# A change to a kernel

A Trainium2 kernel in raw Bass. Each change is traced through the code before it is run; then its result is given, and at the end why.

## The inputs

From the reference program:

~~~python
D_MODEL = 2048
BATCH = 1
SEQ = 256
DEPTH = 2
GRID_W = 64
CTX_LEN = 256
Q_BLOCK = 128
ROPE_THETA = 10000.0
EPS = 1e-6
ALPHA = (2 * DEPTH) ** 0.25
BETA = (8 * DEPTH) ** -0.25
N_EVEN = (DEPTH + 1) // 2
N_ODD = DEPTH // 2
CONV_WIDTH = D_MODEL // 2
CONV_SIZE = 3
MLA_HEADS = D_MODEL // 256
MLA_Q_RANK = 512
MLA_KV_RANK = 512
MLA_NOPE = 128
MLA_ROPE = 64
MLA_V = 128
MIX_EVEN = CONV_WIDTH + MLA_HEADS * MLA_V
EVEN_IN = 3 * CONV_WIDTH + MLA_Q_RANK + MLA_KV_RANK + MLA_ROPE + MIX_EVEN
GQA_HEAD_DIM = 128
GQA_HEADS = D_MODEL // GQA_HEAD_DIM
GQA_KV_HEADS = GQA_HEADS // 4
GQA_GROUP = GQA_HEADS // GQA_KV_HEADS
MIX_ODD = GQA_HEADS * GQA_HEAD_DIM
ODD_IN = MIX_ODD + 2 * GQA_KV_HEADS * GQA_HEAD_DIM + MIX_ODD
DEPTH_2 = 1
W_BRANCH = D_MODEL // 2
N_BRANCH = 3
NA_HEADS = 16
NA_HEAD_DIM = W_BRANCH // NA_HEADS
NA_WIN_H = 8
NA_WIN_W = 16
POOL_WINDOWS = (2, 4, 8, 16)
POOL_GROUPS = len(POOL_WINDOWS)
POOL_GROUP_DIM = W_BRANCH // POOL_GROUPS
RWKV_LORA = 64
def setup_inputs(seed=0):
    out = dict(first_inputs(seed))
    for name, value in second_inputs(seed + 1).items():
        if name != "x":
            out[name + "_2"] = value
    return out
def setup_inputs(seed=0):
    import zlib
    import numpy as np
    out = dict(_drawn_inputs(seed))
    spreads = {}
    factors = {'ctx': 8.0,
     'c_ctx': 4.717,
     'b_mod': 8.0,
     'a_q_norm': 8.0,
     'a_w_qb': 8.0,
     'a_kv_norm': 8.0,
     'a_w_kvb': 4.69,
     'c_w_in': 3.213,
     'c_q_norm': 8.0,
     'c_k_norm': 8.0,
     'c_w_out': 3.177,
     'norm_g_2': 3.87,
     'b_mod_2': 3.977,
     'na_rpb_2': 200.0,
     'pool_scale_2': 14.931,
     'rw_w2_2': 8.0,
     'rw_k_k_2': 128.843,
     'rw_k_a_2': 4.744,
     'rw_lnx_g_2': 64.0,
     'rw_lnx_b_2': 200.0}
    for name, (base, spread) in spreads.items():
        noise = np.random.default_rng([zlib.crc32(name.encode()), seed]).standard_normal(out[name].shape)
        drawn = base * np.exp(spread * noise) if base else spread * noise
        out[name] = jnp.asarray(drawn.astype(out[name].dtype))
    for name, factor in factors.items():
        out[name] = (out[name] * factor).astype(out[name].dtype)
    return out
~~~

## The kernel

This version passes the check below. Parts that the changes do not touch are left out, as marked.

~~~python
import math
from contextlib import ExitStack
import concourse.bass as bass
from concourse import mybir
F32 = mybir.dt.float32
ALU = mybir.AluOpType
ACT = mybir.ActivationFunctionType
AX = mybir.AxisListType.X
ds = bass.ds
P = 128
D = 2048
SEQ = 256
W = D // 2
KD = D // P
NCH = 512
# ... lines 16 to 25 left out
W_CHUNK = 64
HG = 4
N_LEVELS = 5
def padded_row(tb):
    return (tb // 2) * (SEQ + 2) + 1 + (tb % 2) * P
def all_dma(eng, pairs, sem):
# ... lines 32 to 34 left out
def seed(eng, *sems):
    for sem in sems:
        eng.sem_inc(sem, 1)
def wait(eng, sem, count):
    eng.wait_ge(sem, count + 1)
def gemm(nc, name, act_tile, KT, segments, kmap="kp", side=None):
# ... lines 41 to 43 left out
    with ExitStack() as st:
        wbuf = [st.enter_context(nc.sbuf_tensor(f"{name}_w{s}", [P, KT, NCH], F32)) for s in range(2)]
        stage = [st.enter_context(nc.sbuf_tensor(f"{name}_o{s}", [P, 4, NCH], F32)) for s in range(2)]
        ps = [st.enter_context(nc.psum_tensor(f"{name}_ps{s}", [P, 4, NCH], F32)) for s in range(2)]
# ... lines 48 to 56 left out
        def walk(eng, piece):
            uses, tiles, g = [0, 0], [0, 0], 0
            for seg in segments:
# ... lines 60 to 62 left out
                pairs = full // 2 if full >= 4 else 0
# ... lines 64 to 116 left out
def turn(nc, name, ident, tiles, width, out, norm=False, scale=None, shift=None):
# ... lines 118 to 121 left out
    with ExitStack() as st:
# ... lines 123 to 126 left out
        stat = st.enter_context(nc.sbuf_tensor(f"{name}_stat", [P, 4], F32))
        ps = [st.enter_context(nc.psum_tensor(f"{name}_ps{s}", [P, NCH], F32)) for s in range(4)]
        loaded = [nc.alloc_semaphore(f"{name}_loaded{s}") for s in range(2)]
        read_out = [nc.alloc_semaphore(f"{name}_read_out{s}") for s in range(2)]
        ready, turned, squared, rooted = [nc.alloc_semaphore(f"{name}_{s}")
# ... lines 132 to 143 left out
        def evict(eng, n, tb, part):
            for b in range(part, NB, 2):
                eng.wait_ge(turned, NB * n + b + 1)
# ... lines 147 to 155 left out
                last.then_inc(read_out[part], 1)
        @block.sync
        def _(sp):
            for n, tb, terms, s, loads, count in plan:
                if n >= 2:
                    sp.wait_ge(turned, NB * (n - 1))
                all_dma(sp, loads, loaded[s])
        @block.vector
        def _(v):
            for n, tb, terms, s, loads, count in plan:
# ... lines 166 to 173 left out
                if norm:
# ... lines 175 to 178 left out
                    v.tensor_scalar(stat[:, 1:2], stat[:, 0:1], 1.0 / width, EPS,
                                    ALU.mult, ALU.add).then_inc(squared, 1)
# ... lines 181 to 185 left out
                v.sem_inc(ready, 1)
# ... lines 187 to 195 left out
        def _(pe):
            per = [(NB + 1) // 2, NB // 2]
            for n, tb, terms, s, loads, count in plan:
                pe.wait_ge(ready, n + 1)
                for b in range(NB):
# ... lines 201 to 205 left out
                    mm.then_inc(turned, 1)
def columns(nc, name, ident, jobs):
    with ExitStack() as st:
# ... lines 209 to 211 left out
        ps = [st.enter_context(nc.psum_tensor(f"{name}_ps{n}", [P, P], F32)) for n in range(len(jobs))]
        loaded, added, turned = [nc.alloc_semaphore(f"{name}_{s}")
# ... lines 214 to 225 left out
        def _(v):
# ... lines 227 to 231 left out
            v.sem_inc(added, 1)
            for n, (rows, plus, o) in enumerate(jobs):
                v.wait_ge(turned, n + 1)
                v.tensor_copy(o, ps[n][:, :R[n]])
        @block.tensor
        def _(pe):
            pe.wait_ge(added, 1)
            for n in range(len(jobs)):
                pe.transpose(ps[n][:, :R[n]], a[n][:, :], ident[:R[n], :R[n]]).then_inc(turned, 1)
def add_and_norm(nc, name, tiles, gates, gain, bias, alpha, layer_norm):
    NG = len(gates)
    with ExitStack() as st:
# ... lines 244 to 247 left out
        stat = st.enter_context(nc.sbuf_tensor(f"{name}_stat", [P, 8], F32))
        vec_loaded, squared, rooted, normed = [nc.alloc_semaphore(f"{name}_{s}")
                                               for s in ("vec_loaded", "squared", "rooted", "normed")]
        loaded = [nc.alloc_semaphore(f"{name}_loaded{s}") for s in range(2)]
# ... lines 252 to 265 left out
        def _(v):
# ... lines 267 to 270 left out
            for n, (x, y, dst, g) in enumerate(tiles):
# ... lines 272 to 285 left out
                v.tensor_scalar(stat[:, 3:4], stat[:, 2:3], 1.0 / D, EPS, ALU.mult, ALU.add).then_inc(squared, 1)
# ... lines 287 to 303 left out
def rotate_heads(nc, name, items, cos_sin, gains=None):
# ... lines 305 to 307 left out
    def make(st):
# ... lines 309 to 312 left out
        stat = st.enter_context(nc.sbuf_tensor(f"{name}_stat", [P, 4, hmax], F32))
        half = st.enter_context(nc.sbuf_tensor(f"{name}_half", [P, hmax], F32))
        tables, squared, rooted, done, half_made = [nc.alloc_semaphore(f"{name}_{s}")
                                                    for s in ("tables", "squared", "rooted", "done", "half_made")]
        loaded = [nc.alloc_semaphore(f"{name}_loaded{s}") for s in range(2)]
# ... lines 318 to 322 left out
        def gpsimd_program(pool):
# ... lines 324 to 327 left out
            if gains:
                pool.memset(half[:, :], 0.5).then_inc(half_made, 1)
                pool.wait_ge(half_made, 1)
            for n, (arr, H, _d, tb, gl) in enumerate(items):
                if gains:
                    pool.wait_ge(squared, n + 1)
                    pool.tensor_tensor(stat[:, 2, :H], stat[:, 1, :H], half[:, :H], ALU.pow).then_inc(rooted, 1)
# ... lines 335 to 339 left out
        def vector_program(v):
            v.wait_ge(tables, 16 * n_tables)
            for n, (arr, H, _d, tb, gl) in enumerate(items):
# ... lines 343 to 345 left out
                if gains:
# ... lines 347 to 350 left out
                    v.tensor_scalar(stat[:, 1, :H], stat[:, 0, :H], 1.0 / d, EPS, ALU.mult, ALU.add).then_inc(squared, 1)
# ... lines 352 to 373 left out
                v.sem_inc(done, 1)
# ... lines 375 to 382 left out
def attention(nc, name, ident, loops, heads, q_tiles, parts, q_src, k_src, v_src, dv, out,
# ... lines 384 to 396 left out
    with ExitStack() as st:
        def sb(n, shape):
            return st.enter_context(nc.sbuf_tensor(f"{name}_{n}", shape, F32))
# ... lines 400 to 403 left out
        mk = sb("mask", [P, q_tiles, 2 * P]) if bias else None
# ... lines 405 to 409 left out
        ps = [st.enter_context(nc.psum_tensor(f"{name}_ps{b}", [P, NCH], F32)) for b in range(8)]
# ... lines 411 to 432 left out
        def _(sp):
            seed(sp, qk_loaded, v_loaded, bias_loaded, mask_loaded, transposed, t_copied, scored, maxed, exped,
                 p_turned, p_copied, summed, scaled, out_free)
            if bias:
                sp.dma_start(mk[:, :, :], mask.rearrange("(t p) k -> p t k", p=P)).then_inc(mask_loaded, 16)
# ... lines 438 to 447 left out
        def _(pe):
            def body(o, i, it):
                wait(pe, qk_loaded, it * n_qk + n_qk)
                wait(pe, p_copied, it * UN)
                pe.sem_inc(fence, 1)
# ... lines 453 to 538 left out
        def _(pool):
            def body(o, i, it):
# ... lines 541 to 544 left out
                pool.sem_inc(out_free, 1)
            bodies(pool, body)
def short_conv(nc, name, proj, conv_w, out):
    def make(st):
# ... lines 549 to 553 left out
        loaded = [nc.alloc_semaphore(f"{name}_loaded{s}") for s in range(2)]
# ... lines 555 to 587 left out
def partial_mods(nc, name, cond, jobs):
    pairs = 3 * D // NCH // 2
    def make(st):
        wbuf = [st.enter_context(nc.sbuf_tensor(f"{name}_w{s}", [P, KD, NCH], F32)) for s in range(2)]
        acc = [st.enter_context(nc.sbuf_tensor(f"{name}_acc{s}", [P, 2, NCH], F32)) for s in range(2)]
        loaded, ready, acc_stored, acc_free = [[nc.alloc_semaphore(f"{name}_{n}{s}") for s in range(2)]
                                               for n in ("loaded", "ready", "acc_stored", "acc_free")]
        def gpsimd_program(pool):
# ... lines 596 to 599 left out
            for j, (w, cset, out) in enumerate(jobs):
                def body(i, more):
                    for s in range(2):
                        pool.wait_ge(ready[s], i + (j * pairs + 1))
# ... lines 604 to 607 left out
                        pool.wait_ge(acc_stored[s], i * 16 + 16 * (j * pairs + 1))
                        pool.sem_inc(acc_free[s], 1)
# ... lines 610 to 614 left out
        def vector_program(v):
            for j, (w, cset, out) in enumerate(jobs):
                with v.Fori(0, pairs) as i:
                    for s in range(2):
                        wait(v, acc_free[s], i + j * pairs)
                        v.wait_ge(loaded[s], i * 16 + 16 * (j * pairs + 1))
# ... lines 621 to 628 left out
                        v.sem_inc(ready[s], 1)
        return vector_program, gpsimd_program
    return make
def sum_mods(nc, name, jobs):
    NC = 3 * D // NCH
    with ExitStack() as st:
        ones = st.enter_context(nc.sbuf_tensor(f"{name}_ones", [P, 1], F32))
        part = [st.enter_context(nc.sbuf_tensor(f"{name}_part{s}", [P, 3 * D], F32)) for s in range(2)]
        row = [st.enter_context(nc.sbuf_tensor(f"{name}_row{s}", [1, 3 * D], F32)) for s in range(2)]
        ps = [st.enter_context(nc.psum_tensor(f"{name}_ps{b}", [1, NCH], F32)) for b in range(8)]
        made, summed, copied = [nc.alloc_semaphore(f"{name}_{s}") for s in ("made", "summed", "copied")]
        loaded, stored = [[nc.alloc_semaphore(f"{name}_{n}{s}") for s in range(2)] for n in ("loaded", "stored")]
        block = st.enter_context(nc.Block())
        @block.sync
        def _(sp):
            for n, (src, dst) in enumerate(jobs):
                if n >= 2:
                    sp.wait_ge(summed, NC * (n - 1))
                sp.dma_start(part[n % 2][:, :], src).then_inc(loaded[n % 2], 16)
# ... lines 648 to 674 left out
def pooling(nc, name, proj, mix, pool_w, pool_scale, out):
    G, GD = 4, W // 4
    with ExitStack() as st:
# ... lines 678 to 683 left out
        ps = [st.enter_context(nc.psum_tensor(f"{name}_ps{b}", [P, 2, GD], F32)) for b in range(G)]
        py = [st.enter_context(nc.psum_tensor(f"{name}_py{b}", [P, 2, GD], F32)) for b in range(G)]
        loaded, pooled, copied, mapped, scaled, stored = [
            nc.alloc_semaphore(f"{name}_{s}") for s in ("loaded", "pooled", "copied", "mapped", "scaled", "stored")]
# ... lines 688 to 725 left out
NH, HD = 16, 64
F_A, F_B, F_K, F_BH, F_KH, F_WC, F_V, F_R = range(8)
def rwkv_mix(nc, name, proj, I, rw):
    mixed, feat = rw["mixed"], rw["feat"]
    def make(st):
        def sb(n, shape):
            return st.enter_context(nc.sbuf_tensor(f"{name}_{n}", shape, F32))
        z = [sb(f"z{j}", [P, 3, W]) for j in range(3)]
        vec, kk, stat, half = sb("vec", [P, 4, W]), sb("kk", [P, W]), sb("stat", [P, 4, NH]), sb("half", [P, NH])
        vec_loaded, loaded, squared, rooted, done, stored, half_made = [nc.alloc_semaphore(f"{name}_{s}") for s in (
            "vec_loaded", "loaded", "squared", "rooted", "done", "stored", "half_made")]
        def gpsimd_program(pool):
            pool.memset(half[:, :], 0.5).then_inc(half_made, 1)
            pool.wait_ge(half_made, 1)
            n_loads = n_stores = 0
            for n in range(4):
# ... lines 742 to 749 left out
                pool.tensor_tensor(stat[:, 1, :], stat[:, 0, :], half[:, :], ALU.pow).then_inc(rooted, 1)
# ... lines 751 to 755 left out
        def vector_program(v):
            v.wait_ge(vec_loaded, 64)
            for n in range(4):
# ... lines 759 to 772 left out
                v.tensor_reduce(stat[:, 0, :], z[1][:, 1, :].rearrange("p (h c) -> p h c", h=NH), AX,
                                ALU.add).then_inc(squared, 1)
# ... lines 775 to 784 left out
def rwkv_features(nc, name, ident, proj, I, C, rw, spare):
    feat, bonus = rw["feat"], rw["bonus"]
    with ExitStack() as st:
        def sb(n, shape):
            return st.enter_context(nc.sbuf_tensor(f"{name}_{n}", shape, F32))
        vec = sb("vec", [P, 6, W])
        lora_w = sb("lora_w", [P, 2, W])
        sums = sb("sums", [P, 2, 4, P])
# ... lines 793 to 799 left out
        ps = [st.enter_context(nc.psum_tensor(f"{name}_ps{b}", [P, W], F32)) for b in range(4)]
        loaded = [nc.alloc_semaphore(f"{name}_loaded{s}") for s in range(2)]
# ... lines 802 to 830 left out
        def _(v):
            v.wait_ge(vec_loaded, n_vec)
            def add_biases(step):
# ... lines 834 to 838 left out
                v.sem_inc(pre_biased, 1)
            for n in range(4):
# ... lines 841 to 844 left out
                for d in range(2):
# ... lines 846 to 883 left out
                    v.sem_inc(feats_done, 1)
        @block.tensor
        def _(pe):
            pe.wait_ge(vec_loaded, n_vec)
            for n in range(4):
                wait_loaded(pe, n)
                pe.wait_ge(exps_ready, 2 * n)
                pe.transpose(ps[2][:, 0:P], lora[n % 2][:, :], ident).then_inc(lora_turned, 1)
# ... lines 892 to 907 left out
        def _(act):
            for n in range(4):
# ... lines 910 to 913 left out
                act.sem_inc(lora_ready, 1)
                for d in range(2):
# ... lines 916 to 920 left out
                    act.sem_inc(gates_ready, 1)
# ... lines 922 to 931 left out
                    act.sem_inc(exps_ready, 1)
        @block.gpsimd
        def _(pool):
            for n in range(4):
                rows = slice(n * P, (n + 1) * P)
                for d in range(2):
                    pool.wait_ge(feats_done, 2 * n + d + 1)
                    o = outs[d]
                    jobs = [(feat[d, f, rows, :], o[:, f, :]) for f in range(6)]
                    if n < 2:
                        jobs.append((feat[d, F_R, rows, :], o[:, 6, :]))
                        if d == 1:
                            jobs.append((bonus[rows, :], work[:, 2, :]))
                    all_dma(pool, jobs, stored[d])
            for d in range(2):
                pool.wait_ge(stored[d], n_stored(4, d))
def rwkv_scan(nc, name, ident, C, rw):
    feat, scan = rw["feat"], rw["scan"]
    GW = HG * HD
# ... lines 951 to 963 stand in the diff
        dg, m, yo = sb("dg", [P, HG, HD]), sb("m", [P, HG, HD]), sb("yo", [P, HG, HD])
        ps = [[st.enter_context(nc.psum_tensor(f"{name}_ps{d}{b}", [P, HG, P], F32)) for b in range(4)] for d in range(2)]
        tables = nc.alloc_semaphore(f"{name}_tables")
        fences = [nc.alloc_semaphore(f"{name}_fence{n}") for n in range(2)]
        raw_loaded = [[nc.alloc_semaphore(f"{name}_raw_loaded{d}{s}") for s in range(2)] for d in range(2)]
        pe_done, dve_done, act_done, pool_done, y_stored, y_free = [
            [nc.alloc_semaphore(f"{name}_{s}{d}") for d in range(2)]
            for s in ("pe_done", "dve_done", "act_done", "pool_done", "y_stored", "y_free")]
        block = st.enter_context(nc.Block())
        steps = [([2, 3, 0, 1][s], [3, 2, 1, 0][s], s >= 2) for s in range(4)]
# ... lines 974 to 982 stand in the diff
        sem_of = {"pe": pe_done, "dve": dve_done, "act": act_done, "pool": pool_done}
        total = {e: sum(len(stages(e, s[2])) for s in steps) for e in sem_of}
# ... lines 985 to 992 stand in the diff
            seed(sp, tables)
            for d in range(2):
                seed(sp, *raw_loaded[d], pe_done[d], dve_done[d], act_done[d], pool_done[d], y_free[d])
            sp.dma_start(masks[:, :, :, :], C["masks"].rearrange("d i s t -> s d i t")).then_inc(tables, 16)
            sp.dma_start(eye2[:, :], C["eye2"]).then_inc(tables, 16)
            groups = NH // HG
            def load(d, s, g):
                tf, tr, lat = steps[s]
                r = (tf, tr)[d] * P
                nf = 8 if lat else 7
                sp.dma_start(raw[s % 2][d][:, :nf, :],
                             feat[d, :nf, r:r + P, ds(g * GW, GW)].rearrange("f t c -> t f c")
                             ).then_inc(raw_loaded[d][s % 2], 16)
            def body(g, more):
                for s, to in ((0, (2, g)), (1, (3, g))) + (((2, (0, g + 1)), (3, (1, g + 1))) if more else ()):
                    for d in range(2):
                        after(sp, d, "pe", g, s, "chain2")
                        sp.sem_inc(fences[1], 1)
                        after(sp, d, "pool", g, s, "dg")
                        sp.sem_inc(fences[1], 1)
# ... lines 1013 to 1022 left out
        def _(pe):
            def head(t, h, j):
                b = 64 * (h % 2)
                return t[b:b + 64, 2 * j + h // 2, :]
            def turned(d, g, s, lat):
                loaded(pe, d, g, s)
                if s == 0:
                    wait(pe, dve_done[d], g * total["dve"])
                    wait(pe, act_done[d], g * total["act"])
                else:
                    after(pe, d, "dve", g, s - 1, "m2")
                    after(pe, d, "act", g, s - 1, "y" if steps[s - 1][2] else "outer")
                for j, f in enumerate((F_A, F_B, F_K, F_R)[:4 if lat else 3]):
                    for p in range(2):
                        mm = pe.transpose(ps[d][j // 2][:, 2 * (j % 2) + p, :], raw[s % 2][d][:, f, p * P:(p + 1) * P], ident)
                mm.then_inc(pe_done[d], 1)
# ... lines 1039 to 1060 stand in the diff
                    after(pe, d, "act", g, s, "av")
                    after(pe, d, "pool", g, s, f"lt{k}")
# ... lines 1063 to 1108 stand in the diff
                    after(pe, d, "dve", g, s, "pm" if i == 0 else "m1")
                    pe.sem_inc(fences[0], 1)
                    c = (d + i) % 2
                    a, b = slice(64 * c, 64 * c + 64), slice(64 * (1 - c), 64 * (1 - c) + 64)
                    for h in range(HG):
                        mm = pe.matmul(ps[d][0][b, h, i * HD:(i + 1) * HD], pm[d][a, h, :], m[d][a, h, :],
                                       start=True, stop=True)
                    mm.then_inc(pe_done[d], 1)
                return f
            def y(d, g, s, lat):
# ... lines 1119 to 1134 stand in the diff
            with pe.Fori(0, NH // HG) as g:
                for s, (tf, tr, lat) in enumerate(steps):
                    for stage in stages("pe", lat):
                        for d in range(2):
                            run[stage](d, g, s, lat)
        @block.vector
        def _(v):
            wait(v, tables, 32)
            def ft_(d, g, s, lat):
                after(v, d, "pe", g, s, "turned")
# ... lines 1145 to 1176 stand in the diff
            def pm_(d, g, s, lat):
                after(v, d, "pe", g, s, "outer")
                after(v, d, "pool", g, s, "dg")
                v.tensor_tensor(pm[d][:, :, :], ps[d][1][:, :, :HD], dg[d][:, :, :], ALU.add).then_inc(dve_done[d], 1)
            def m_(i):
                def f(d, g, s, lat):
                    after(v, d, "pe", g, s, f"chain{i + 1}")
                    if i == 0:
                        after(v, d, "act", g, s, "outer")
                    c = (d + i) % 2
                    b = slice(64 * (1 - c), 64 * (1 - c) + 64)
# ... lines 1188 to 1194 stand in the diff
                v.drain()
                for d in range(2):
                    v.memset(m[d][:, :, :], 0.0)
                v.drain()
                for s, (tf, tr, lat) in enumerate(steps):
                    for stage in stages("dve", lat):
                        for d in range(2):
                            run[stage](d, g, s, lat)
        @block.scalar
        def _(act):
            def copies(name_of_product, pairs):
                def f(d, g, s, lat):
                    after(act, d, "pe", g, s, name_of_product)
                    for dst, src in pairs(d, lat):
                        act.activation(dst, src, ACT.Copy)
                    act.drain()
                    act.sem_inc(act_done[d], 1)
                return f
            def y(d, g, s, lat):
                after(act, d, "pe", g, s, "y")
                wait(act, y_free[d], g * 2 + (s - 2))
# ... lines 1216 to 1228 stand in the diff
                        for d in range(2):
                            run[stage](d, g, s, lat)
# ... lines 1231 to 1237 stand in the diff
                        after(pool, d, "dve", g, s, "at")
                        pool.tensor_tensor(tm[d][:, :, :], tm[d][:, :, :], eye, ALU.add)
                        pool.tensor_tensor(tmt[d][:, :, :], tmt[d][:, :, :], eye, ALU.add).then_inc(pool_done[d], 1)
                    for k in levels:
                        for d in range(2):
                            pool.tensor_tensor(lt[d][:, k - 1, :, :], at[d][:, :, :], mask(d, FIRST + k),
                                               ALU.mult).then_inc(pool_done[d], 1)
# ... lines 1245 to 1252 stand in the diff
                            after(pool, d, "act", g, s, "y")
                            pool.dma_start(scan[d, r:r + P, ds(g * GW, GW)],
                                           yo[d][:, :, :].rearrange("p h c -> p (h c)")).then_inc(y_stored[d], 16)
                        for d in range(2):
                            pool.wait_ge(y_stored[d], g * 32 + 16 * (s - 1))
                            pool.sem_inc(y_free[d], 1)
def rwkv_readout(nc, name, rw, I, out):
    def make(st):
        def sb(n, shape):
            return [st.enter_context(nc.sbuf_tensor(f"{name}_{n}{s}", shape, F32)) for s in range(2)]
        y, y2, bo, stat = sb("y", [P, W]), sb("y2", [P, W]), sb("bonus", [P, W]), sb("stat", [P, 5, NH])
        affine = st.enter_context(nc.sbuf_tensor(f"{name}_affine", [P, 2, W], F32))
        loaded, squared, rooted, done, stored = [nc.alloc_semaphore(f"{name}_{s}") for s in (
            "loaded", "squared", "rooted", "done", "stored")]
        half = st.enter_context(nc.sbuf_tensor(f"{name}_half", [P, NH], F32))
        half_made = nc.alloc_semaphore(f"{name}_half_made")
        def gpsimd_program(pool):
            pool.memset(half[:, :], 0.5).then_inc(half_made, 1)
# ... lines 1271 to 1276 left out
            for t in range(2):
                pool.wait_ge(squared, t + 1)
                pool.tensor_tensor(stat[t][:, 3, :], stat[t][:, 2, :], half[:, :], ALU.pow).then_inc(rooted, 1)
# ... lines 1280 to 1282 left out
        def vector_program(v):
            v.wait_ge(loaded, 16 * 8)
            for t in range(2):
                yt, zt, s = y[t][:, :], y2[t][:, :], stat[t]
                y3, z3 = [a.rearrange("p (h c) -> p h c", h=NH) for a in (yt, zt)]
                v.tensor_tensor(yt, yt, zt, ALU.add)
                v.drain()
                v.tensor_reduce(s[:, 0, :], y3, AX, ALU.add)
# ... lines 1291 to 1299 left out
                v.tensor_scalar(s[:, 2, :], s[:, 0, :], 1.0 / HD, LNX_EPS, ALU.mult, ALU.add).then_inc(squared, 1)
# ... lines 1301 to 1309 left out
                v.tensor_tensor(yt, yt, bo[t][:, :], ALU.add).then_inc(done, 1)
# ... lines 1311 to 1316 left out
def build(nc, I, C, result, kind="Internal", upto=99):
# ... lines 1318 to 1343 left out
    with ExitStack() as st:
        ident_t = st.enter_context(nc.sbuf_tensor("ident", [P, P], F32))
        turned = st.enter_context(nc.sbuf_tensor("turned", [P, KD * 4 * P], F32))
# ... lines 1347 to 1349 left out
        ident = ident_t[:, :]
        def xt(T, base=0):
# ... lines 1352 to 1355 left out
        with ExitStack() as s2:
            raw = s2.enter_context(nc.sbuf_tensor("cond_raw", [P, 2, 2, KD], F32))
            zero = s2.enter_context(nc.sbuf_tensor("zero", [4, 4096], F32))
            loaded, zeroed, stored = [nc.alloc_semaphore(n) for n in ("cond_loaded", "zeroed", "zeros_stored")]
# ... lines 1360 to 1502 left out
        attention(nc, "att_h", ident, (1, 8), 2, 2, (64,),
# ... lines 1504 to 1508 left out
                  mask=C["na_mask"])
# ... lines 1510 to 1532 left out
        turn(nc, "merged", ident, [(tb, [(rows(branch[b], tb), rows(merge, tb)[:, b * D:(b + 1) * D]) for b in range(3)])
# ... lines 1534 to 1542 left out
def constants(np):
    f = np.float32
    C = {"ident": np.eye(P, dtype=f)}
    t = np.arange(SEQ)
    pos = (np.floor(t / 64).astype(f), (t % 64).astype(f))
    for d in (64, 128):
        half = d // 4
        inv = (f(10000.0) ** (-np.arange(half, dtype=f) / f(half))).astype(f)
        c, s = [], []
        for p in pos:
            ang = p[:, None] * inv[None, :]
            c += [np.cos(ang), np.cos(ang)]
            s += [-np.sin(ang), np.sin(ang)]
        C[f"rope{d}"] = np.stack([np.concatenate(c, 1), np.concatenate(s, 1)]).astype(f)
    col = t % 64
    start = np.clip(col - 8, 0, 48)
    seen = (col[None, :] >= start[:, None]) & (col[None, :] < start[:, None] + 16)
    C["na_mask"] = np.where(seen, f(0), f(NEG_INF)).astype(f)
    mix = np.zeros((4, SEQ, SEQ), np.float64)
    for g, win in enumerate((2, 4, 8, 16)):
        for q in range(SEQ):
            lo, hi = max(q - win // 2, 0), min(q + win // 2, SEQ)
            mix[g, lo:hi, q] = 1.0 / (hi - lo)
            mix[g, q, q] -= 1.0
    C["pool_mix"] = mix.astype(f)
    i = np.arange(P)
    same = (i[:, None] // W_CHUNK) == (i[None, :] // W_CHUNK)
    before, upto = i[:, None] < i[None, :], i[:, None] <= i[None, :]
# ... lines 1571 to 1583 stand in the diff
def kernel(**inputs):
    import numpy as np
    import concourse.bacc as _bacc
    from concourse.bass_utils import run_bass_kernel_spmd as _run
    nc = _bacc.Bacc("TRN2", target_bir_lowering=False, num_devices=1)
    arrays, I, C = {}, {}, {}
    for name in _INS:
        arrays[f"in_{name}"] = np.ascontiguousarray(inputs[name])
        I[name] = nc.dram_tensor(f"in_{name}", arrays[f"in_{name}"].shape, F32, kind="ExternalInput").ap()
    made = constants(np)
    rpb = np.asarray(inputs["na_rpb_2"])[0]
    t = np.arange(SEQ)
    row, col = t // 64, t % 64
    dr = row[None, :] - row[:, None] + 7
    dc = np.clip(col[None, :] - col[:, None] + 15, 0, 30)
    made["na_bias"] = np.ascontiguousarray(rpb[:, dr, dc])
    for name, a in made.items():
        arrays[f"const_{name}"] = a
        C[name] = nc.dram_tensor(f"const_{name}", a.shape, F32, kind="ExternalInput").ap()
# ... lines 1603 to 1606 left out
~~~

## The check

Each version is built for the chip and then run in the instruction-level simulator with its race detector on. The run must end, and the outputs must be finite and agree with the reference within bounds. A version can fail by a data race, a semaphore race, a deadlock, NaN or inf, wrong values, a read of memory that it has not written, or a refusal by the build. The simulator fills memory that was never written with NaN and refuses most reads of bytes that still belong to an earlier tile. The race detector takes semaphore waits and drains, with what follows from them, as order. Queue order serves between TensorE's matmuls and transposes, except in the row-tile case below; on another engine it does not order a compute instruction's write after an earlier compute instruction's read, whatever the distance. It also counts as data races, when nothing orders them, two engines on one PSUM bank and 32-partition quadrant, reads included; two matmuls from different row tiles of one tiling mode into one bank and quadrant; and two Pool instructions in which different Q7 cores both read or both write the same 16 partitions, the cores being counted from each operand's start partition. A wait on an engine's compute instruction covers its earlier compute instructions. Most reads of SBUF or PSUM bytes last written under another tensor's name are refused, padding included.

## Change 1, to the kernel above

~~~diff
--- before.py
+++ after.py
@@ -951,13 +951,13 @@
     with ExitStack() as st:
         def sb(n, shape):
             return [st.enter_context(nc.sbuf_tensor(f"{name}_{n}{d}", shape, F32)) for d in range(2)]
-        masks = st.enter_context(nc.sbuf_tensor(f"{name}_masks", [P, 2, N_LEVELS + 4, P], F32))
+        masks = st.enter_context(nc.sbuf_tensor(f"{name}_masks", [P, 2, N_LEVELS + 4, HD], F32))
         eye2 = st.enter_context(nc.sbuf_tensor(f"{name}_eye2", [P, HD], F32))
         raw = [sb(f"raw{s}_", [P, 8, GW]) for s in range(2)]
         ft = sb("ft", [P, 8, P])
-        at, akt, rbt, rkt = sb("at", [P, HG, P]), sb("akt", [P, HG, P]), sb("rbt", [P, HG, P]), sb("rkt", [P, HG, P])
-        lt = sb("lt", [P, N_LEVELS, HG, P])
-        tm, tmt, y1 = sb("tm", [P, HG, P]), sb("tmt", [P, HG, P]), sb("y1", [P, HG, P])
+        at, akt, rbt, rkt = [sb(n, [P, HG, HD]) for n in ("at", "akt", "rbt", "rkt")]
+        lt = sb("lt", [P, N_LEVELS, HG, HD])
+        tm, tmt, y1 = sb("tm", [P, HG, HD]), sb("tmt", [P, HG, HD]), sb("y1", [P, HG, HD])
         av = sb("av", [P, HG, HD])
         tz = sb("tz", [P, HG, P])
         pm, m0, q = sb("pm", [P, HG, HD]), sb("m0", [P, HG, HD]), sb("q", [P, HG, HD])
@@ -974,9 +974,9 @@
         levels = range(1, N_LEVELS + 1)
         def stages(eng, lat):
             return {
-                "pe": ["turned", "products"] + ["rb"] * lat + ["av"] + [f"{a}{k}" for k in levels for a in ("half", "level")]
+                "pe": ["turned", "products", "av"] + [f"{a}{k}" for k in levels for a in ("half", "level")]
                 + ["tz", "outer", "chain1"] + ["y"] * lat + ["chain2"],
-                "dve": ["ft", "at", "ak"] + ["rbt"] * lat + [f"level{k}" for k in levels] + ["pm", "m1", "m2"],
+                "dve": ["ft", "at", "ak"] + [f"level{k}" for k in levels] + ["pm", "m1", "m2"],
                 "act": ["ft", "av"] + [f"half{k}" for k in levels] + ["tz", "outer"] + ["y"] * lat,
                 "pool": ["eye"] + [f"lt{k}" for k in levels] + ["dg"],
             }[eng]
@@ -985,8 +985,11 @@
         def after(eng, d, who, g, s, stage):
             n = sum(len(stages(who, x[2])) for x in steps[:s]) + stages(who, steps[s][2]).index(stage) + 1
             wait(eng, sem_of[who][d], g * total[who] + n)
-        def mask(d, i, hs=HG):
-            return masks[:, d, i, :].unsqueeze(1).broadcast_to([P, hs, P])
+        def mask(d, i):
+            return masks[:, d, i, :].unsqueeze(1).broadcast_to([P, HG, HD])
+        def half_bank(d, b, o):
+            return ps[d][b][:, 2 * o:2 * o + 2, :].rearrange("p a (b c) -> p (a b) c", c=HD)
+        chunks = [slice(0, HD), slice(HD, P)]
         STRICT, UPTO, FIRST, FIRST_T = 0, 1, 2, N_LEVELS + 3
         @block.sync
         def _(sp):
@@ -1039,22 +1042,18 @@
             def products(d, g, s, lat):
                 after(pe, d, "dve", g, s, "ft")
                 after(pe, d, "act", g, s, "ft")
-                for b, o, x, y in ((2, 0, 1, 0), (2, 2, 0, 1), (0, 0, 2, 0)) + (((0, 2, 2, 3),) if lat else ()):
-                    for h in range(HG):
-                        mm = pe.matmul(ps[d][b + h % 2][:, o + h // 2, :], head(ft[d], h, x), head(ft[d], h, y),
-                                       start=True, stop=True)
-                mm.then_inc(pe_done[d], 1)
-            def rb(d, g, s, lat):
-                after(pe, d, "dve", g, s, "at")
-                for h in range(HG):
-                    mm = pe.matmul(ps[d][2 + h % 2][:, h // 2, :], head(ft[d], h, 1), head(ft[d], h, 3),
-                                   start=True, stop=True)
+                for b, o, x, y in ((2, 0, 1, 0), (2, 1, 0, 1), (0, 0, 2, 0)) + (((0, 1, 2, 3), (3, 0, 1, 3)) if lat else ()):
+                    for hp in range(0, HG, 2):
+                        for h, c in ((hp, 0), (hp + 1, 1), (hp, 1), (hp + 1, 0)):
+                            mm = pe.matmul(half_bank(d, b, o)[chunks[c], h, :], head(ft[d], h, x)[:, chunks[c]],
+                                           head(ft[d], h, y)[:, chunks[c]], start=True, stop=True)
                 mm.then_inc(pe_done[d], 1)
             def av_(d, g, s, lat):
                 after(pe, d, "dve", g, s, "ak")
                 for h in range(HG):
-                    mm = pe.matmul(ps[d][0][:, h, :HD], akt[d][:, h, :], raw[s % 2][d][:, F_V, h * HD:(h + 1) * HD],
-                                   start=True, stop=True)
+                    for c in chunks:
+                        mm = pe.matmul(half_bank(d, 0, 0)[c, h, :], akt[d][c, h, :],
+                                       raw[s % 2][d][c, F_V, h * HD:(h + 1) * HD], start=True, stop=True)
                 mm.then_inc(pe_done[d], 1)
             def half(k):
                 def f(d, g, s, lat):
@@ -1063,46 +1062,53 @@
                     if k > 1:
                         after(pe, d, "dve", g, s, f"level{k - 1}")
                     for h in range(HG):
-                        mm = pe.matmul(ps[d][0][:, h, :], lt[d][:, k - 1, h, :], tm[d][:, h, :], start=True, stop=True)
+                        for c in chunks:
+                            mm = pe.matmul(half_bank(d, 0, 0)[c, h, :], lt[d][c, k - 1, h, :], tm[d][c, h, :],
+                                           start=True, stop=True)
                     mm.then_inc(pe_done[d], 1)
                 return f
             def level(k):
                 def f(d, g, s, lat):
                     after(pe, d, "act", g, s, f"half{k}")
-                    if k == 1 and lat:
-                        after(pe, d, "dve", g, s, "rbt")
                     if k < N_LEVELS:
                         for h in range(HG):
-                            pe.matmul(ps[d][1][:, h, :], tmt[d][:, h, :], y1[d][:, h, :], start=True, stop=True)
+                            for c in chunks:
+                                pe.matmul(half_bank(d, 1, 0)[c, h, :], tmt[d][c, h, :], y1[d][c, h, :],
+                                          start=True, stop=True)
                     for h in range(HG):
-                        mm = pe.matmul(ps[d][3][:, h, :], y1[d][:, h, :], tmt[d][:, h, :], start=True, stop=True)
+                        for c in chunks:
+                            mm = pe.matmul(half_bank(d, 3, 0)[c, h, :], y1[d][c, h, :], tmt[d][c, h, :],
+                                           start=True, stop=True)
                     mm.then_inc(pe_done[d], 1)
                 return f
             def tz_(d, g, s, lat):
                 after(pe, d, "dve", g, s, f"level{N_LEVELS}")
-                for h in range(HG):
-                    pe.matmul(ps[d][0][:, h, :HD], tmt[d][:, h, :], raw[s % 2][d][:, F_A, h * HD:(h + 1) * HD],
-                              start=True, stop=True)
-                    mm = pe.matmul(ps[d][0][:, h, HD:], tmt[d][:, h, :], av[d][:, h, :], start=True, stop=True)
+                for part in range(2):
+                    for h in range(HG):
+                        for c in chunks:
+                            x = av[d][c, h, :] if part else raw[s % 2][d][c, F_A, h * HD:(h + 1) * HD]
+                            mm = pe.matmul(ps[d][0][c, h, part * HD:(part + 1) * HD], tmt[d][c, h, :], x,
+                                           start=True, stop=True)
                 mm.then_inc(pe_done[d], 1)
             def outer(d, g, s, lat):
                 after(pe, d, "act", g, s, "tz")
                 pe.sem_inc(fences[0], 1)
                 x = raw[s % 2][d]
-                for c in range(2):
-                    a, b = slice(64 * c, 64 * c + 64), slice(64 * (1 - c), 64 * (1 - c) + 64)
+                for h in range(HG):
+                    ch = slice(h * HD, (h + 1) * HD)
+                    for a in chunks:
+                        pe.matmul(ps[d][1][a, h, :HD], tz[d][a, h, :HD], x[a, F_BH, ch], start=True, stop=True)
+                    for a, b in (chunks, chunks[::-1]):
+                        pe.matmul(ps[d][3][b, h, :HD], x[a, F_BH, ch], tz[d][a, h, HD:], start=True, stop=False)
+                    for a, b in (chunks, chunks[::-1]):
+                        mm = pe.matmul(ps[d][3][b, h, :HD], x[a, F_KH, ch], x[a, F_V, ch], start=False, stop=True)
+                if lat:
                     for h in range(HG):
                         ch = slice(h * HD, (h + 1) * HD)
-                        pe.matmul(ps[d][1][a, h, :HD], tz[d][a, h, :HD], x[a, F_BH, ch], start=True, stop=True)
-                        pe.matmul(ps[d][3][b, h, :HD], x[a, F_BH, ch], tz[d][a, h, HD:], start=True, stop=False)
-                        mm = pe.matmul(ps[d][3][b, h, :HD], x[a, F_KH, ch], x[a, F_V, ch], start=False, stop=True)
-                if lat:
-                    for c in range(2):
-                        a = slice(64 * c, 64 * c + 64)
-                        for h in range(HG):
-                            ch = slice(h * HD, (h + 1) * HD)
-                            pe.matmul(ps[d][2][a, h, :HD], tz[d][:, h, :HD], rbt[d][:, h, a], start=True, stop=False)
-                            mm = pe.matmul(ps[d][2][a, h, :HD], x[:, F_R, ch], ident[:, a], start=False, stop=True)
+                        for a in chunks:
+                            pe.matmul(ps[d][2][a, h, :HD], tz[d][a, h, :HD], rbt[d][a, h, :], start=True, stop=False)
+                        for a in chunks:
+                            mm = pe.matmul(ps[d][2][a, h, :HD], x[a, F_R, ch], ident[a, a], start=False, stop=True)
                 mm.then_inc(pe_done[d], 1)
             def chain(i):
                 def f(d, g, s, lat):
@@ -1119,16 +1125,15 @@
                 after(pe, d, "dve", g, s, "m1")
                 after(pe, d, "act", g, s, "outer")
                 for h in range(HG):
-                    o = ps[d][1][:, h, :HD]
-                    pe.matmul(o, rbt[d][:, h, :], tz[d][:, h, HD:], start=True, stop=False, skip_group_check=True)
-                    pe.matmul(o, rkt[d][:, h, :], raw[s % 2][d][:, F_V, h * HD:(h + 1) * HD], start=False, stop=False,
-                              skip_group_check=True)
-                    for c in range(2):
-                        a = slice(64 * c, 64 * c + 64)
-                        mm = pe.matmul(ps[d][1][a, h, :HD], q[d][a, h, :], m[d][a, h, :], start=False, stop=True,
-                                       skip_group_check=True)
+                    ch = slice(h * HD, (h + 1) * HD)
+                    for a in chunks:
+                        pe.matmul(ps[d][1][a, h, :HD], rbt[d][a, h, :], tz[d][a, h, HD:], start=True, stop=False)
+                    for a in chunks:
+                        pe.matmul(ps[d][1][a, h, :HD], rkt[d][a, h, :], raw[s % 2][d][a, F_V, ch], start=False, stop=False)
+                    for a in chunks:
+                        mm = pe.matmul(ps[d][1][a, h, :HD], q[d][a, h, :], m[d][a, h, :], start=False, stop=True)
                 mm.then_inc(pe_done[d], 1)
-            run = {"turned": turned, "products": products, "rb": rb, "av": av_, "tz": tz_, "outer": outer,
+            run = {"turned": turned, "products": products, "av": av_, "tz": tz_, "outer": outer,
                    "chain1": chain(0), "chain2": chain(1), "y": y}
             for k in levels:
                 run[f"half{k}"], run[f"level{k}"] = half(k), level(k)
@@ -1145,32 +1150,25 @@
                 v.tensor_copy(ft[d][:, 0:4, :], ps[d][0][:, :, :]).then_inc(dve_done[d], 1)
             def at_(d, g, s, lat):
                 after(v, d, "pe", g, s, "products")
-                for e in range(2):
-                    a_t, a = ps[d][2 + e][:, 0:2, :], ps[d][2 + e][:, 2:4, :]
-                    v.tensor_tensor(at[d][:, e::2, :], a_t, mask(d, STRICT, 2), ALU.mult)
-                    v.tensor_tensor(tmt[d][:, e::2, :], a_t, mask(d, FIRST, 2), ALU.mult)
-                    v.tensor_tensor(tm[d][:, e::2, :], a, mask(d, FIRST_T, 2), ALU.mult)
+                a_t, a = half_bank(d, 2, 0), half_bank(d, 2, 1)
+                v.tensor_tensor(at[d][:, :, :], a_t, mask(d, STRICT), ALU.mult)
+                v.tensor_tensor(tmt[d][:, :, :], a_t, mask(d, FIRST), ALU.mult)
+                v.tensor_tensor(tm[d][:, :, :], a, mask(d, FIRST_T), ALU.mult)
                 v.drain()
                 v.sem_inc(dve_done[d], 1)
             def ak(d, g, s, lat):
-                for e in range(2):
-                    v.tensor_tensor(akt[d][:, e::2, :], ps[d][e][:, 0:2, :], mask(d, STRICT, 2), ALU.mult)
-                    if lat:
-                        v.tensor_tensor(rkt[d][:, e::2, :], ps[d][e][:, 2:4, :], mask(d, UPTO, 2), ALU.mult)
-                v.drain()
-                v.sem_inc(dve_done[d], 1)
-            def rbt_(d, g, s, lat):
-                after(v, d, "pe", g, s, "rb")
-                for e in range(2):
-                    v.tensor_tensor(rbt[d][:, e::2, :], ps[d][2 + e][:, 0:2, :], mask(d, UPTO, 2), ALU.mult)
+                v.tensor_tensor(akt[d][:, :, :], half_bank(d, 0, 0), mask(d, STRICT), ALU.mult)
+                if lat:
+                    v.tensor_tensor(rkt[d][:, :, :], half_bank(d, 0, 1), mask(d, UPTO), ALU.mult)
+                    v.tensor_tensor(rbt[d][:, :, :], half_bank(d, 3, 0), mask(d, UPTO), ALU.mult)
                 v.drain()
                 v.sem_inc(dve_done[d], 1)
             def level(k):
                 def f(d, g, s, lat):
                     after(v, d, "pe", g, s, f"level{k}")
                     if k < N_LEVELS:
-                        v.tensor_tensor(tm[d][:, :, :], tm[d][:, :, :], ps[d][1][:, :, :], ALU.add)
-                    v.tensor_tensor(tmt[d][:, :, :], tmt[d][:, :, :], ps[d][3][:, :, :], ALU.add)
+                        v.tensor_tensor(tm[d][:, :, :], tm[d][:, :, :], half_bank(d, 1, 0), ALU.add)
+                    v.tensor_tensor(tmt[d][:, :, :], tmt[d][:, :, :], half_bank(d, 3, 0), ALU.add)
                     v.drain()
                     v.sem_inc(dve_done[d], 1)
                 return f
@@ -1188,7 +1186,7 @@
                     v.tensor_tensor(m[d][b, :, :], ps[d][0][b, :, i * HD:(i + 1) * HD], m0[d][b, :, :],
                                     ALU.add).then_inc(dve_done[d], 1)
                 return f
-            run = {"ft": ft_, "at": at_, "ak": ak, "rbt": rbt_, "pm": pm_, "m1": m_(0), "m2": m_(1)}
+            run = {"ft": ft_, "at": at_, "ak": ak, "pm": pm_, "m1": m_(0), "m2": m_(1)}
             for k in levels:
                 run[f"level{k}"] = level(k)
             with v.Fori(0, NH // HG) as g:
@@ -1216,13 +1214,13 @@
                 act.activation(yo[d][:, :, :], ps[d][1][:, :, :HD], ACT.Copy).then_inc(act_done[d], 1)
             run = {
                 "ft": copies("turned", lambda d, lat: [(ft[d][:, 4:8 if lat else 6, :], ps[d][1][:, 0:4 if lat else 2, :])]),
-                "av": copies("av", lambda d, lat: [(av[d][:, :, :], ps[d][0][:, :, :HD])]),
+                "av": copies("av", lambda d, lat: [(av[d][:, :, :], half_bank(d, 0, 0))]),
                 "tz": copies("tz", lambda d, lat: [(tz[d][:, :, :], ps[d][0][:, :, :])]),
                 "outer": copies("outer", lambda d, lat: [(m0[d][:, :, :], ps[d][3][:, :, :HD])]
                                 + ([(q[d][:, :, :], ps[d][2][:, :, :HD])] if lat else [])),
                 "y": y}
             for k in levels:
-                run[f"half{k}"] = copies(f"half{k}", lambda d, lat: [(y1[d][:, :, :], ps[d][0][:, :, :])])
+                run[f"half{k}"] = copies(f"half{k}", lambda d, lat: [(y1[d][:, :, :], half_bank(d, 0, 0))])
             with act.Fori(0, NH // HG) as g:
                 for s, (tf, tr, lat) in enumerate(steps):
                     for stage in stages("act", lat):
@@ -1231,7 +1229,7 @@
         @block.gpsimd
         def _(pool):
             wait(pool, tables, 32)
-            eye = ident.unsqueeze(1).broadcast_to([P, HG, P])
+            eye = eye2[:, :].unsqueeze(1).broadcast_to([P, HG, HD])
             with pool.Fori(0, NH // HG) as g:
                 for s, (tf, tr, lat) in enumerate(steps):
                     for d in range(2):
@@ -1245,8 +1243,7 @@
                     for d in range(2):
                         loaded(pool, d, g, s)
                         pool.tensor_tensor(dg[d][:, :, :], raw[s % 2][d][:, F_WC, :].rearrange("p (h c) -> p h c", h=HG),
-                                           eye2[:, :].unsqueeze(1).broadcast_to([P, HG, HD]),
-                                           ALU.mult).then_inc(pool_done[d], 1)
+                                           eye, ALU.mult).then_inc(pool_done[d], 1)
                     if lat:
                         for d in range(2):
                             r = (tf, tr)[d] * P
@@ -1571,13 +1568,13 @@
     rate = -math.exp(-0.5)
     C["sums"] = np.stack([np.stack([same * m * rate for m in (b, u, ~u, np.ones_like(u))])
                           for b, u in ((before, upto), (before.T, upto.T))]).astype(f)
-    masks = []
+    masks, h = [], i[:W_CHUNK]
     for b, u in ((before, upto), (before.T, upto.T)):
-        levels = []
+        b, u, levels = b[:W_CHUNK, :W_CHUNK], u[:W_CHUNK, :W_CHUNK], []
         for k in range(N_LEVELS + 1):
-            lo, hi = (i // 2 ** k), (i // 2 ** (k + 1))
+            lo, hi = (h // 2 ** k), (h // 2 ** (k + 1))
             levels.append((hi[:, None] == hi[None, :]) & (lo[:, None] != lo[None, :]) & b)
-        masks.append(np.stack([same & b, same & u] + levels + [levels[0].T]))
+        masks.append(np.tile(np.stack([b, u] + levels + [levels[0].T]), (1, 2, 1)))
     C["masks"] = np.stack(masks).astype(f)
     C["eye2"] = np.concatenate([np.eye(HD, dtype=f)] * 2)
     return C
~~~

### Trace

1. The hunks, in order.
 - Buffers: `masks` shrinks to [P,2,9,64]. `at, akt, rbt, rkt, lt, tm, tmt, y1` shrink from 128 to 64 columns per head.
 - `stages`: drops "rb" from pe and "rbt" from dve.
 - `mask` loses `hs`. `half_bank` and `chunks` are new.
 - `products`: writes banks 2, 0 and (lat) 3 in 64-partition pieces. `rb` is removed.
 - `av_`, `half`, `level`, `tz_`: 64-row pieces into banks 0, 1, 3.
 - `outer`: loops reordered, and the bank 2 product is now block diagonal.
 - `y`: bank 1, all pieces 64 rows.
 - DVE `at_`, `ak`, `level`: read through `half_bank`. `rbt` is made in `ak`.
 - ACT `av` and `half{k}` copies read `half_bank(d, 0, 0)`.
 - Pool: `eye` is built from `eye2`.
 - `constants`: 64-wide masks, tiled twice over partitions.

2. Mask shapes. `levels` has 6 entries for k = 0..5. With `[b, u]` and `levels[0].T` that makes 9, which equals N_LEVELS + 4. The stack is [9,64,64] and `np.tile(..., (1, 2, 1))` gives [9,128,64]. Two directions give [2,9,128,64], and "d i s t -> s d i t" gives [128,2,9,64], the size of `masks`. FIRST_T = 8 is the last index. The 64 by 64 mask is the same in both chunks, since levels up to k=5 group by at most 64. This closes.

3. `half_bank`: `ps[d][b][:, 2*o:2*o+2, :]` is [P,2,128], and the rearrange gives [P,4,64]. o=0 is columns 0..255 and o=1 is 256..511. Each matmul output is 64 columns inside one 2 KiB bank. Legal.

4. Stage counts. "rb" leaves pe and "rbt" leaves dve, with their waits `after(pe, d, "dve", g, s, "at")` in `rb`, `after(v, d, "pe", g, s, "rb")` and the wait in `level(1)`. Does any remaining wait name a removed stage? `level` now waits only on act "half{k}", and no other printed line names either. `total` is computed from the same lists, and each remaining stage increments once. No deadlock from the counts.

5. `rbt` data. PE writes bank 3 half 0 in `products` for lat. DVE `ak` follows `at_`, which waited for "products", so the read is covered. `av_` waits for "ak", `half1` follows it on PE, ACT copies `half1`, and only then does `level(1)` write bank 3. The DVE read is ordered before that write. `rbt` is rewritten only after the next lat "products", whose completion covers the earlier PE `y`. Closed.

6. `products`, row tiles. `head` takes `b = 64 * (h % 2)`, so an even head contracts over SBUF partitions 0..63 (row tile 0) and an odd head over 64..127 (row tile 64). The output partitions are `chunks[c]`, and the bank is `b` for every head. For (b,o,x,y) = (2,0,1,0), hp = 0 the sequence is:
 - h=0,c=0: row tile 0, bank 2, partitions 0..63, columns 0..63.
 - h=1,c=1: row tile 64, bank 2, partitions 64..127, columns 64..127.
 - h=0,c=1: row tile 0, bank 2, partitions 64..127, columns 0..63.
 - h=1,c=0: row tile 64, bank 2, partitions 0..63, columns 64..127.
 All have K=64, M=64, so they share one tiling mode.

7. Do two different row tiles meet in one bank and quadrant? The second and third matmuls both write bank 2, quadrants 2 and 3, from row tiles 64 and 0. Between them stands no wait and no semaphore; only the last `mm` of the stage carries `then_inc`. The interleaving keeps the first pair apart, and the third and fourth, but not the second and third. At hp = 2 the first matmul (h=2, row tile 0, partitions 0..63) also follows the fourth (h=1, row tile 64, partitions 0..63).

8. Could queue order close this? The check says queue order serves between TensorE instructions except across row tiles. The Trainium skill's PSUM page says different row tiles cannot access the same PSUM bank at the same time and that software must keep them apart. Measured there, two TensorE writes from different row tiles of one mode into one bank and quadrant raise PSUM_COLLISION, or give silently wrong sums at small widths. Disjoint columns (h=0 in 0..63, h=1 in 64..127) do not help, because the rule goes by bank and quadrant. The TensorE page says matmuls complete in program order, yet it also shows matmuls of different row tiles running together, with starts about 4 ns apart. Completion order does not separate their writes.

9. What did the old lines do? `ps[d][b + h % 2]` sent even heads to bank b and odd heads to b+1, so each bank received a single row tile. The removed `e::2` reads on DVE matched that. The new `half_bank(d, b, o)` drops the `h % 2`, so the separation is gone. The suspicion stands.

10. The other PE stages. In `av_`, `half`, `level` and `tz_`, chunk c of the operands writes partitions c, so each quadrant sees one row tile. In `outer`, bank 1 pairs a with a, and bank 3 pairs a with b in `(chunks, chunks[::-1])`, always the opposite one. Bank 2 pairs a with a. In `y`, all three products pair a with a. No cross-tile pair within any of these stages.

11. Accumulation groups. In `outer`, bank 3 opens start=True in quadrants 2,3 and then in 0,1, and both then accumulate. The regions are separate quadrants, and each head's group closes before the next head's start. `y` is the same in bank 1. Values hold.

12. `outer` bank 2: `x[a, F_R, ch]` is [64,64] and moving `ident[a, a]` is the 64 identity on the same partitions. The result is the transposed chunk at partitions a, as `q` needs. `rbt[d][a, h, :]` is block local, and the old mask `same & u` was zero across chunks. The arithmetic is equivalent.

13. Pool: `eye` from `eye2` is two stacked 64 identities, broadcast over heads. `wait(pool, tables, 32)` covers its load. Fine.

14. Weighing. Sizes, masks, stage counts and the arithmetic hold. `products` issues same-mode matmuls from row tiles 0 and 64 into the same quadrants of bank 2 with nothing between them. It does so at g=0, s=0, before any later stage, for both directions and on every schedule. The forecast is a data race on a PSUM bank, met at the second and third matmul of the first `products` stage.

Verdict before the run: it fails with a data race (chance of passing: 4 in 100).

### Result

The version failed with a data race.

~~~text
PsumBankConflict: PSUM bank conflict (core 0): PE WRITE(scan_ps02) and the earlier PE WRITE(scan_ps02) both use PSUM bank 2, partitions 64-95, and nothing orders them: the earlier instruction is PE instruction #4886 and engine PE is only synchronized with PE instructions through #4878. PSUM collision: two Tensor Engine matmuls from different row tiles (stationary operands at SBUF partitions 64 and 0, tiling mode 64x64) write the same PSUM bank quadrant (partitions 64-127 and 64-127) without ordering. The PE array runs different row tiles of one tiling mode concurrently; on trn2 this is NRT error 1004 (PSUM_COLLISION) at 4 or more fp32 columns per matmul and silently wrong sums at 1-2 columns.
Prior Instruction I-9112 :  PE Matmult out=[dt.float32@scan_ps02_set+32832:[[512, 64], [1, 64]]] in=[dt.float32@scan_ft0_set+65600:[[1024, 64], [1, 64]], dt.float32@scan_ft0_set+65856:[[1024, 64], [1, 64]]] start_tensor_calc=True stop_tensor_calc=True tile_size=(64, 64) tile_position=(64, 64) 
Current Instruction I-9113 :  PE Matmult out=[dt.float32@scan_ps02_set+32768:[[512, 64], [1, 64]]] in=[dt.float32@scan_ft0_set+64:[[1024, 64], [1, 64]], dt.float32@scan_ft0_set+320:[[1024, 64], [1, 64]]] start_tensor_calc=True stop_tensor_calc=True tile_size=(64, 64) tile_position=(0, 64) 
~~~

## Trying a fix

Steps 6 and 7 already found this fault. The message's I-9112 is h=1, c=1 (tile position (64, 64)) and I-9113 is h=0, c=1 (tile position (0, 64)), both writing `scan_ps02` partitions 64-127. PE's order reaches only #4878, before #4886. Even heads must complete before odd heads start.

~~~diff
--- before.py
+++ after.py
@@ -975,5 +975,5 @@
         def stages(eng, lat):
             return {
-                "pe": ["turned", "products", "av"] + [f"{a}{k}" for k in levels for a in ("half", "level")]
+                "pe": ["turned", "evens", "products", "av"] + [f"{a}{k}" for k in levels for a in ("half", "level")]
                 + ["tz", "outer", "chain1"] + ["y"] * lat + ["chain2"],
                 "dve": ["ft", "at", "ak"] + [f"level{k}" for k in levels] + ["pm", "m1", "m2"],
@@ -1040,13 +1040,19 @@
                         mm = pe.transpose(ps[d][j // 2][:, 2 * (j % 2) + p, :], raw[s % 2][d][:, f, p * P:(p + 1) * P], ident)
                 mm.then_inc(pe_done[d], 1)
-            def products(d, g, s, lat):
-                after(pe, d, "dve", g, s, "ft")
-                after(pe, d, "act", g, s, "ft")
-                for b, o, x, y in ((2, 0, 1, 0), (2, 1, 0, 1), (0, 0, 2, 0)) + (((0, 1, 2, 3), (3, 0, 1, 3)) if lat else ()):
-                    for hp in range(0, HG, 2):
-                        for h, c in ((hp, 0), (hp + 1, 1), (hp, 1), (hp + 1, 0)):
-                            mm = pe.matmul(half_bank(d, b, o)[chunks[c], h, :], head(ft[d], h, x)[:, chunks[c]],
-                                           head(ft[d], h, y)[:, chunks[c]], start=True, stop=True)
-                mm.then_inc(pe_done[d], 1)
+            def products(odd):
+                def f(d, g, s, lat):
+                    if odd:
+                        after(pe, d, "pe", g, s, "evens")
+                        pe.sem_inc(fences[0], 1)
+                    else:
+                        after(pe, d, "dve", g, s, "ft")
+                        after(pe, d, "act", g, s, "ft")
+                    for b, o, x, y in ((2, 0, 1, 0), (2, 1, 0, 1), (0, 0, 2, 0)) + (((0, 1, 2, 3), (3, 0, 1, 3)) if lat else ()):
+                        for h in range(odd, HG, 2):
+                            for c in chunks:
+                                mm = pe.matmul(half_bank(d, b, o)[c, h, :], head(ft[d], h, x)[:, c],
+                                               head(ft[d], h, y)[:, c], start=True, stop=True)
+                    mm.then_inc(pe_done[d], 1)
+                return f
             def av_(d, g, s, lat):
                 after(pe, d, "dve", g, s, "ak")
@@ -1134,5 +1140,5 @@
                         mm = pe.matmul(ps[d][1][a, h, :HD], q[d][a, h, :], m[d][a, h, :], start=False, stop=True)
                 mm.then_inc(pe_done[d], 1)
-            run = {"turned": turned, "products": products, "av": av_, "tz": tz_, "outer": outer,
+            run = {"turned": turned, "evens": products(0), "products": products(1), "av": av_, "tz": tz_, "outer": outer,
                    "chain1": chain(0), "chain2": chain(1), "y": y}
             for k in levels:
~~~

Each product stage now uses one row tile, and the odd heads wait on the `pe_done` increment of the even heads' last matmul, which covers the earlier ones. The counts follow, since `after` and `total` read the same list. The new risks are that the detector may not take PE's wait on its own increment as order, and that later 64-row stages, never yet reached, may hide a second fault. A pass is likely. Chance of passing: 80 in 100.

The patched version passed the check.

The run confirms the cause, though the patched version was not run on a chip. The patch cures the fault with more order than needed: odd heads wait even for even-head matmuls in other banks and quadrants, so the interleaving of row tiles in `products` is lost. "Even heads must complete" is too strong: a bank per parity would also serve. The added `pe.sem_inc(fences[0], 1)` was not tested alone.

## Why change 1 failed

The trace reached the real cause. The rule stands in the check's text and on the Trainium skill's PSUM page: different row tiles of one tiling mode may not write one bank and quadrant unordered. Before the change, `b + h % 2` protected these lines with one bank per parity. A chip would meet the fault: at 64 fp32 columns per matmul the page gives PSUM_COLLISION, error 1004.

The trace in hindsight. The forecast was right. Step 7 decided it, with step 8 ruling out queue order and step 9 showing the lost `h % 2`. The pair that step 7 named first is exactly the pair in the message.

The result bears out step 8's point that disjoint columns do not help. The failing run stopped in `products`, so it left the later stages in steps 10 to 12 untested. The patched version leaves those stages as the change wrote them, and it passed the check, which agrees with these steps.

To carry over. When matmul outputs are repacked into fewer PSUM banks, list for each pair that no wait or drain orders, consecutive or not, the stationary operand's start partition and the output's bank and quadrants. Different row tiles of one tiling mode need different banks or quadrants, or a wait or drain that orders them, even where their columns are disjoint.
